# Expert MLP stage: up projection split across two PSUM banks, with weight splitting, transposes and evacuations re-ordered inside the tile loop

A Trainium2 kernel in raw Bass, reviewed for correctness before it was run.

## The reference

~~~python
import jax, jax.numpy as jnp
from jax import lax
import numpy as np
D_MODEL = 1024
BATCH = 1
SEQ = 4096
DEPTH = 1
CHUNK = 64
N_META = 16
WINDOW = 128
WIN_CHUNKS = WINDOW // CHUNK
HEAD_DIM = 64
N_Q_HEADS = 8
N_KV_HEADS = 2
Q_PER_KV = N_Q_HEADS // N_KV_HEADS
ATTN_WIDTH = N_Q_HEADS * HEAD_DIM
KV_WIDTH = N_KV_HEADS * HEAD_DIM
CONV_WIDTH = D_MODEL // 2
CONV_K = 3
N_BRANCH = 2
N_GROUPS = 4
EXPERTS_PER_GROUP = 8
N_EXPERTS = N_GROUPS * EXPERTS_PER_GROUP
TOP_K = 2
EXPERT_HIDDEN = D_MODEL // 2
LN_EPS = 1e-5
NEG_INF = -1e30
IN_WIDTHS = (ATTN_WIDTH, KV_WIDTH, KV_WIDTH, CONV_WIDTH, CONV_WIDTH, CONV_WIDTH, N_BRANCH * D_MODEL)
IN_COLS = sum(IN_WIDTHS)
IN_SPLITS = tuple(int(c) for c in np.cumsum(IN_WIDTHS)[:-1])
kernel_name = "hybrid_swa_sink_shortconv_hiermoe_deepnorm"
def _layernorm(x, g, b):
    xf = x.astype(jnp.float32)
    mu = jnp.mean(xf, axis=-1, keepdims=True)
    var = jnp.mean(jnp.square(xf - mu), axis=-1, keepdims=True)
    y = (xf - mu) * lax.rsqrt(var + LN_EPS) * g.astype(jnp.float32) + b.astype(jnp.float32)
    return y.astype(x.dtype)
def _alibi_slopes():
    s = 2.0 ** (-8.0 * (np.arange(N_Q_HEADS) + 1) / N_Q_HEADS)
    return jnp.asarray(s, dtype=jnp.float32).reshape(N_KV_HEADS, Q_PER_KV)
def _alibi_bias(qpos, kpos, valid):
    dist = jnp.abs(qpos[:, :, None] - kpos[:, None, :]).astype(jnp.float32)
    bias = -_alibi_slopes()[:, :, None, None, None] * dist
    return jnp.where(valid[:, None, :], bias, NEG_INF)
def _sink_attend(q, k, v, bias, sinks):
    s = jnp.einsum('bnqkgd,bnskd->bkgnqs', q.astype(jnp.float32), k.astype(jnp.float32))
    s = s * (HEAD_DIM ** -0.5) + bias
    sink = sinks.astype(jnp.float32).reshape(N_KV_HEADS, Q_PER_KV)[None, :, :, None, None, None]
    sink = jnp.broadcast_to(sink, s.shape[:-1] + (1,))
    p = jax.nn.softmax(jnp.concatenate([s, sink], axis=-1), axis=-1)[..., :-1]
    o = jnp.einsum('bkgnqs,bnskd->bnqkgd', p, v.astype(jnp.float32))
    return o.astype(q.dtype)
def _window_attention(q, k, v, sinks):
    B, L, _ = q.shape
    S = L - N_META
    nc = S // CHUNK
    q = q.reshape(B, L, N_KV_HEADS, Q_PER_KV, HEAD_DIM)
    k = k.reshape(B, L, N_KV_HEADS, HEAD_DIM)
    v = v.reshape(B, L, N_KV_HEADS, HEAD_DIM)
    qm, km, vm = q[:, :N_META], k[:, :N_META], v[:, :N_META]
    mpos = jnp.arange(N_META)
    bias_m = _alibi_bias(mpos[None], mpos[None], jnp.ones((1, N_META), dtype=bool))
    o_meta = _sink_attend(qm[:, None], km[:, None], vm[:, None], bias_m, sinks)[:, 0]
    qr = q[:, N_META:].reshape(B, nc, CHUNK, N_KV_HEADS, Q_PER_KV, HEAD_DIM)
    kr = k[:, N_META:].reshape(B, nc, CHUNK, N_KV_HEADS, HEAD_DIM)
    vr = v[:, N_META:].reshape(B, nc, CHUNK, N_KV_HEADS, HEAD_DIM)
    shifts = list(range(WIN_CHUNKS - 1, 0, -1))
    def _band(t, tm):
        pad = ((0, 0), (0, 0), (0, 0), (0, 0), (0, 0))
        parts = [jnp.broadcast_to(tm[:, None], (B, nc, N_META, N_KV_HEADS, HEAD_DIM))]
        for j in shifts:
            parts.append(jnp.pad(t, ((0, 0), (j, 0)) + pad[2:])[:, :nc])
        parts.append(t)
        return jnp.concatenate(parts, axis=2)
    kb, vb = _band(kr, km), _band(vr, vm)
    cidx = jnp.arange(nc)[:, None]
    cpos = N_META + cidx * CHUNK + jnp.arange(CHUNK)[None]
    kpos = jnp.concatenate([jnp.broadcast_to(mpos[None], (nc, N_META))]
                           + [cpos - j * CHUNK for j in shifts] + [cpos], axis=1)
    valid = jnp.concatenate([jnp.ones((nc, N_META), dtype=bool)]
                            + [jnp.broadcast_to(cidx >= j, (nc, CHUNK)) for j in shifts]
                            + [jnp.ones((nc, CHUNK), dtype=bool)], axis=1)
    o_real = _sink_attend(qr, kb, vb, _alibi_bias(cpos, kpos, valid), sinks)
    return jnp.concatenate([o_meta.reshape(B, N_META, ATTN_WIDTH),
                            o_real.reshape(B, S, ATTN_WIDTH)], axis=1)
def _causal_depthwise_conv(u, w):
    return lax.conv_general_dilated(u, w[:, None, :].astype(u.dtype), window_strides=(1,),
                                    padding=[(CONV_K - 1, 0)],
                                    dimension_numbers=('NWC', 'WIO', 'NWC'),
                                    feature_group_count=u.shape[-1])
def _mixer(h, w_in, sinks, conv_w, w_attn_out, w_conv_out, w_o):
    proj = h @ w_in
    q, k, v, cb, cc, ch, gates = jnp.split(proj, IN_SPLITS, axis=-1)
    y_attn = _window_attention(q, k, v, sinks) @ w_attn_out
    y_conv = (cb * _causal_depthwise_conv(cc * ch, conv_w)) @ w_conv_out
    g = jax.nn.sigmoid(gates.astype(jnp.float32)).astype(h.dtype)
    g_attn, g_conv = jnp.split(g, N_BRANCH, axis=-1)
    return (g_attn * y_attn + g_conv * y_conv) @ w_o
def _hier_moe(h, w_rg, b_rg, w_re, b_re, w_gate, w_up, w_down):
    B, L, D = h.shape
    xt = h.reshape(-1, D)
    T = xt.shape[0]
    g_prob = jax.nn.softmax((xt @ w_rg + b_rg).astype(jnp.float32), axis=-1)
    g_top, g_idx = lax.top_k(g_prob, 1)
    e_logits = (xt @ w_re + b_re).astype(jnp.float32).reshape(T, N_GROUPS, EXPERTS_PER_GROUP)
    sel = jnp.broadcast_to(g_idx[:, :, None], (T, 1, EXPERTS_PER_GROUP))
    e_in = jnp.take_along_axis(e_logits, sel, axis=1)[:, 0]
    e_top, e_loc = lax.top_k(e_in, TOP_K)
    weight = g_top * jax.nn.softmax(e_top, axis=-1)
    eid = (g_idx * EXPERTS_PER_GROUP + e_loc).reshape(-1)
    tok = jnp.repeat(jnp.arange(T), TOP_K)
    order = jnp.argsort(eid)
    sizes = jnp.bincount(eid, length=N_EXPERTS).astype(jnp.int32)
    tok_s = tok[order]
    xs = xt[tok_s]
    a = jax.nn.silu(lax.ragged_dot(xs, w_gate, sizes)) * lax.ragged_dot(xs, w_up, sizes)
    ys = lax.ragged_dot(a, w_down, sizes) * weight.reshape(-1)[order][:, None].astype(h.dtype)
    out = jnp.zeros_like(xt).at[tok_s].add(ys)
    return out.reshape(B, L, D)
def setup_inputs(seed: int = 0) -> dict:
    key = jax.random.key(seed)
    ks = jax.random.split(key, 24)
    f32 = jnp.float32
    beta = (8.0 * DEPTH) ** -0.25
    nrm = lambda k, shape, s: jax.random.normal(k, shape, f32) * s
    D = D_MODEL
    col_scale = np.ones((IN_COLS,), np.float32)
    v0 = ATTN_WIDTH + KV_WIDTH
    col_scale[v0:v0 + KV_WIDTH] = beta
    w_in = nrm(ks[2], (DEPTH, D, IN_COLS), D ** -0.5) * jnp.asarray(col_scale)
    return {
        "x": nrm(ks[0], (BATCH, SEQ, D), 1.0),
        "meta_tokens": nrm(ks[1], (N_META, D), 1.0),
        "ln0_g": 1.0 + nrm(ks[3], (D,), 0.02),
        "ln0_b": nrm(ks[4], (D,), 0.02),
        "w_in": w_in,
        "attn_sinks": nrm(ks[5], (DEPTH, N_Q_HEADS), 1.0),
        "conv_w": nrm(ks[6], (DEPTH, CONV_K, CONV_WIDTH), CONV_K ** -0.5),
        "w_attn_out": nrm(ks[7], (DEPTH, ATTN_WIDTH, D), beta * ATTN_WIDTH ** -0.5),
        "w_conv_out": nrm(ks[8], (DEPTH, CONV_WIDTH, D), beta * CONV_WIDTH ** -0.5),
        "w_o": nrm(ks[9], (DEPTH, D, D), beta * D ** -0.5),
        "ln1_g": 1.0 + nrm(ks[10], (DEPTH, D), 0.02),
        "ln1_b": nrm(ks[11], (DEPTH, D), 0.02),
        "w_router_group": nrm(ks[12], (DEPTH, D, N_GROUPS), D ** -0.5),
        "b_router_group": nrm(ks[13], (DEPTH, N_GROUPS), 0.01),
        "w_router_expert": nrm(ks[14], (DEPTH, D, N_EXPERTS), D ** -0.5),
        "b_router_expert": nrm(ks[15], (DEPTH, N_EXPERTS), 0.01),
        "w_exp_gate": nrm(ks[16], (DEPTH, N_EXPERTS, D, EXPERT_HIDDEN), D ** -0.5),
        "w_exp_up": nrm(ks[17], (DEPTH, N_EXPERTS, D, EXPERT_HIDDEN), D ** -0.5),
        "w_exp_down": nrm(ks[18], (DEPTH, N_EXPERTS, EXPERT_HIDDEN, D), beta * EXPERT_HIDDEN ** -0.5),
        "ln2_g": 1.0 + nrm(ks[19], (DEPTH, D), 0.02),
        "ln2_b": nrm(ks[20], (DEPTH, D), 0.02),
    }
def reference(x, meta_tokens, ln0_g, ln0_b, w_in, attn_sinks, conv_w, w_attn_out, w_conv_out,
              w_o, ln1_g, ln1_b, w_router_group, b_router_group, w_router_expert,
              b_router_expert, w_exp_gate, w_exp_up, w_exp_down, ln2_g, ln2_b):
    alpha = (2.0 * DEPTH) ** 0.25
    B = x.shape[0]
    meta = jnp.broadcast_to(meta_tokens[None].astype(x.dtype), (B, N_META, D_MODEL))
    h = _layernorm(jnp.concatenate([meta, x], axis=1), ln0_g, ln0_b)
    for l in range(DEPTH):
        mix = _mixer(h, w_in[l], attn_sinks[l], conv_w[l], w_attn_out[l], w_conv_out[l], w_o[l])
        h = _layernorm(alpha * h + mix, ln1_g[l], ln1_b[l])
        ffn = _hier_moe(h, w_router_group[l], b_router_group[l], w_router_expert[l],
                        b_router_expert[l], w_exp_gate[l], w_exp_up[l], w_exp_down[l])
        h = _layernorm(alpha * h + ffn, ln2_g[l], ln2_b[l])
    return h[:, N_META:]
_drawn_inputs = setup_inputs
def setup_inputs(seed=0):
    import zlib
    import numpy as np
    out = dict(_drawn_inputs(seed))
    spreads = {}
    factors = {'meta_tokens': 64.0,
     'attn_sinks': 33.031,
     'b_router_group': 27.268,
     'b_router_expert': 22.361,
     'ln2_g': 8.065,
     'ln2_b': 8.377,
     'w_attn_out': 4.239}
    for name, (base, spread) in spreads.items():
        noise = np.random.default_rng([zlib.crc32(name.encode()), seed]).standard_normal(out[name].shape)
        drawn = base * np.exp(spread * noise) if base else spread * noise
        out[name] = __import__('jax').numpy.asarray(drawn.astype(out[name].dtype))
    for name, factor in factors.items():
        out[name] = (out[name] * factor).astype(out[name].dtype)
    return out
~~~

## The kernel before

This version passed the check below.

Parts that the change does not touch are left out, as marked.

~~~python
import concourse.bass as bass
from concourse import mybir
from contextlib import ExitStack
import math
FP32 = mybir.dt.float32
F32R = mybir.dt.float32r
I32 = mybir.dt.int32
ALU = mybir.AluOpType
ACT = mybir.ActivationFunctionType
AX = mybir.AxisListType.X
P = 128
ALPHA = 2.0 ** 0.25
LN_EPS = 1e-5
NEG_INF = -1e30
CHUNK = 64
HEAD = 64
HEADS = 8
PAIRS = HEADS // 2
TAPS = 3
TOK = 512
TILES = TOK // P
def hold(eng, sem, value):
    eng.wait_ge(sem, value)
    eng.nop(nofuse=True)
def layernorm_stats(v, rows, x, stats, moments, ln_step, step0, ln_moments):
# ... lines 26 to 34 left out
def mixer(nc, t, x, w_in, w_attn_out, w_conv_out, w_o, h1, logits):
    D = x.shape[1]
    S = x.shape[0]
    KD = D // P
    BLOCKS = S // TOK
    AW = w_attn_out.shape[0]
    CW = w_conv_out.shape[0]
    KA, KC = AW // P, CW // P
    KVW = 128
    META = t["meta"].shape[0]
    PREV = META + CHUNK
    KEYS = PREV + P
    G, E = t["w_rg"].shape[1], t["w_re"].shape[1]
    L = G + E
# ... lines 49 to 64 left out
    N = len(strips)
    RAW = 5
# ... lines 67 to 70 left out
    UNITS = 2 * TILES
# ... lines 72 to 78 left out
    NOUT = len(outputs)
# ... lines 80 to 96 left out
    with ExitStack() as ctx:
        def sb(name, shape, dt=FP32):
            return ctx.enter_context(nc.sbuf_tensor(name, shape, dt))
        def sem(name):
            return ctx.enter_context(nc.semaphore(name))
# ... lines 102 to 162 left out
        banks = [ctx.enter_context(nc.psum_tensor(f"bank{i}", [P, TOK], FP32)) for i in range(8)]
# ... lines 164 to 166 left out
        with ExitStack() as c1, nc.Block() as block:
            def sem1(name):
                return c1.enter_context(nc.semaphore(name))
# ... lines 170 to 350 left out
        RT_AT = {MIX0 + i: i for i in range(TILES + 1)}
        LGT_AT, LG_AT = MIX0 + TILES + 1, MIX0 + TILES + 2
        X_AT = {MIX0 + 8 + i: i for i in range(TILES)}
        LN0_AT = {MIX0 + 8 + 3 * i: i for i in range(TILES)}
        HX_AT = {WO0 - 1 + i: i for i in range(2 * TILES)}
        LNS = 2 * TILES
# ... lines 357 to 361 left out
        with nc.Block() as block:
# ... lines 363 to 409 left out
            def _(a):
                def split_hi(b, s):
                    uses = raw_uses(s, b) if s < N else raw_uses(0, b + 1)
                    a.wait_ge(raw_in[s % RAW], uses)
                    a.wait_ge(strip_done, b * N + s + 1)
                    a.activation(w_hi[:, s % 2, :], raw[:, s % RAW, :], ACT.Copy).then_inc(hi_ready, 1)
                def take(b, s):
                    kind, i = strips[s]
# ... lines 418 to 441 left out
                with a.Fori(0, BLOCKS) as b:
                    for s, (kind, i) in enumerate(strips):
# ... lines 444 to 474 left out
                        if 1 <= n <= UNITS:
                            a.wait_ge(pT_ready, b * UNITS + n)
                            a.activation(pTa[:, (n - 1) % 2, :], tp[0][:, :], ACT.Copy).then_inc(pTa_taken, 1)
                            a.activation(pTb[0:PREV, (n - 1) % 2, :], tp[1][0:PREV, :], ACT.Copy)\
                             .then_inc(pTb_taken, 1)
                        if kind == "cb":
                            a.wait_ge(z_ready, b * KC + i + 1)
                            a.activation(zT_hi[:, i, :], work[3][:, 0:TOK], ACT.Copy).then_inc(zhi_ready, 1)
                        if kind == "out":
# ... lines 484 to 495 left out
            DVE_STEPS = 3 * UNITS + TILES + 2 * TILES + 4 * KC
            @block.vector
            def _(v):
# ... lines 499 to 523 left out
                v.tensor_tensor(w_lo[:, 0, :], raw[:, 0, :], w_hi[:, 0, :].bitcast(FP32), ALU.subtract)\
                 .then_inc(lo_ready, 1)
                with v.Fori(0, BLOCKS) as b:
                    steps = [0]
                    def link(ins):
                        steps[0] += 1
                        ins.then_inc(dve_step, 1)
                        v.wait_ge(dve_step, b * DVE_STEPS + steps[0])
                    def split_lo(s):
                        v.wait_ge(hi_ready, b * N + s + 1)
                        v.tensor_tensor(w_lo[:, s % 2, :], raw[:, s % RAW, :], w_hi[:, s % 2, :].bitcast(FP32),
                                        ALU.subtract).then_inc(lo_ready, 1)
                    def output(s, part=0):
                        n = out_no[(s, part)]
                        if strips[s][0] == "out" and part == 0:
# ... lines 539 to 547 left out
                    for s, (kind, i) in enumerate(strips):
# ... lines 549 to 597 left out
                        if s > CONV0 and strips[s - 1][0] == "cb":
                            i1 = strips[s - 1][1]
                            v.wait_ge(zhi_ready, b * KC + i1 + 1)
                            v.tensor_tensor(zT_lo[:, i1, :], work[3][:, 0:TOK], zT_hi[:, i1, :].bitcast(FP32),
                                            ALU.subtract).then_inc(zlo_ready, 1)
# ... lines 603 to 637 left out
                        if kind == "wo" and i % 4 == 3:
# ... lines 639 to 641 left out
                            for tt in range(TILES):
# ... lines 643 to 646 left out
                                part = h[:, tt, half * TOK:(half + 1) * TOK]
                                v.scalar_tensor_tensor(out=part, in0=part, scalar=ALPHA, in1=quad[tt][:, :],
                                                       op0=ALU.mult, op1=ALU.add).then_inc(wo_taken, 1)
                        if RT_AT.get(s, TILES) < TILES:
# ... lines 651 to 655 left out
                        if s in HX_AT:
                            q = HX_AT[s]
                            v.wait_ge(hx_hi, b * 2 * TILES + q + 1)
                            dst = (slice(None), slice(4 * (q % 2), 4 * (q % 2) + 4),
                                   slice((q // 2) * P, (q // 2 + 1) * P))
                            v.tensor_tensor(hT_lo[dst], tp[q % 2][:, :].rearrange("p (k c) -> p k c", k=4),
                                            hT_hi[dst].bitcast(FP32), ALU.subtract).then_inc(hx_lo, 1)
                    assert steps[0] == DVE_STEPS
# ... lines 664 to 681 left out
            def _(pe):
                def product(out, hi, lo, x_hi, x_lo, first, last):
                    pe.matmul(out, hi, x_hi, start=first, stop=False)
                    pe.matmul(out, hi, x_lo, start=False, stop=False)
                    return pe.matmul(out, lo, x_hi, start=False, stop=last)
                def router_rows(b, i):
                    pe.wait_ge(ln_done, b * LNS + i + 1)
                    for half, taken in ((0, rt_act), (1, rt_dve)):
                        if i:
                            pe.wait_ge(taken, b * TILES + i)
                        for k in range(4):
                            c = (4 * half + k) * P
                            mm = pe.transpose(tp[half][:, k * P:(k + 1) * P], h[:, i, c:c + P], ident[:, :])
                        mm.then_inc(rt_ready, 1)
                def router_product(b, i):
# ... lines 697 to 703 left out
                def router_logits(b):
                    hold(pe, lgT_taken, b + 1)
                    for i in range(TILES):
                        mm = pe.transpose(quad[1][:, i * L:(i + 1) * L], logitsT[0:L, i * P:(i + 1) * P],
                                          ident[0:L, 0:L])
                    mm.then_inc(lg_ready, 1)
                with pe.Fori(0, BLOCKS) as b:
                    pe.wait_ge(hx_lo, b * 2 * TILES + 1)
                    for s, (kind, i) in enumerate(strips):
                        n = s - CONV0
                        if s == CONV0:
                            taken = out_no[(s - 1, 0)]
                            pe.wait_ge(pj_taken[taken % 2], b * (NOUT // 2) + taken // 2 + 2)
                            for tt in range(TILES):
                                mm = pe.transpose(tp[0][:, tt * KVW:(tt + 1) * KVW],
                                                  vT[:, CHUNK + tt * P:CHUNK + (tt + 1) * P], ident[:, :])
                            mm.then_inc(v_ready, 1)
                            pe.wait_ge(vbt_ready, b + 1)
                            for tt in range(TILES):
                                mm = pe.transpose(tp[1][0:PREV, tt * KVW:(tt + 1) * KVW], vBT[:, tt, :], ident[:, :])
                            mm.then_inc(v_ready, 1)
                            pe.wait_ge(carried, b + 1)
                            pe.wait_ge(wo_taken, b * 2 * TILES + 1)
                        if 0 <= n < UNITS:
# ... lines 728 to 730 left out
                            for q in range(2):
                                for g in range(2):
                                    rows = slice(g * HEAD, (g + 1) * HEAD)
                                    qh = qT[rows, 2 * half + q, tt * P:(tt + 1) * P]
                                    mm = pe.matmul(quad[g][:, q * KEYS:(q + 1) * KEYS], qh, kT[rows, tt, :],
                                                   start=True, stop=True)
                            mm.then_inc(s_ready, 1)
                        pe.wait_ge(lo_ready, b * N + RAW + s + 1)
                        if kind == "out" and i == 0:
                            pe.wait_ge(oTlo_ready, b * TILES + TILES)
                            pe.wait_ge(zlo_ready, b * KC + KC)
                        if kind == "wo":
                            half, kk = i // 4, i % 4
# ... lines 744 to 747 left out
                            for tt in range(TILES):
                                if half == 1 and kk == 0:
                                    pe.wait_ge(wo_taken, b * 2 * TILES + tt + 2)
                                toks = slice(tt * P, (tt + 1) * P)
                                for k in range(2):
                                    w = slice(k * TOK, (k + 1) * TOK)
                                    mm = product(quad[tt][:, :], mT_hi[:, 2 * kk + k, toks], mT_lo[:, 2 * kk + k, toks],
                                                 w_hi[:, s % 2, w], w_lo[:, s % 2, w],
                                                 kk == 0 and k == 0, kk == 3 and k == 1)
                                if tt == TILES - 1:
                                    mm.then_inc(strip_done, 1)
                                elif kk == 3:
                                    mm.then_inc(wo_ready, 1)
                        else:
                            if kind == "out":
                                parts = [(oT_hi, oT_lo, 0, KA), (zT_hi, zT_lo, KA, KC)]
                            else:
                                parts = [(hT_hi, hT_lo, 0, KD)]
                            for part, (x_hi, x_lo, k0, ks) in enumerate(parts):
                                no = out_no[(s, part)]
                                pe.wait_ge(pj_taken[no % 2], b * (NOUT // 2) + no // 2 + 1)
                                for k in range(ks):
                                    w = slice((k0 + k) * P, (k0 + k + 1) * P)
                                    mm = product(pj[no % 2][:, :], w_hi[:, s % 2, w], w_lo[:, s % 2, w],
                                                 x_hi[:, k, :], x_lo[:, k, :], k == 0, k == ks - 1)
                                mm.then_inc(strip_done if part == len(parts) - 1 else branch_ready, 1)
                        if n >= 4 and n % 2 == 0 and (n - 4) // 2 < TILES:
                            tt = (n - 4) // 2
                            pe.wait_ge(o_taken, b * TILES + tt + 1)
                            if tt:
                                pe.wait_ge(oTlo_ready, b * TILES + tt)
                            for k in range(KA):
                                mm = pe.transpose(quad[3][:, k * P:(k + 1) * P], o_rows[:, k * P:(k + 1) * P],
                                                  ident[:, :])
                            mm.then_inc(oT_ready, 1)
                        if 2 <= n <= UNITS + 1:
                            tt, half, buf = (n - 2) // 2, n % 2, n % 2
                            pe.wait_ge(pTa_taken, b * UNITS + n - 1)
                            pe.wait_ge(pTb_taken, b * UNITS + n - 1)
                            if half == 0 and tt:
                                pe.wait_ge(o_taken, b * TILES + tt)
                            for q in range(4):
# ... lines 790 to 792 left out
                                out = quad[2][:, head * HEAD:(head + 1) * HEAD]
                                cols = slice(g * HEAD, (g + 1) * HEAD)
                                pe.matmul(out, pTb[0:PREV, buf, q * P:(q + 1) * P], v_before[0:PREV, tt, cols],
                                          start=True, stop=False)
# ... lines 797 to 800 left out
                        if 1 <= n <= UNITS:
# ... lines 802 to 808 left out
                            for q in range(4):
                                pe.transpose(tp[0][:, q * P:(q + 1) * P], prob[:, buf, q, PREV:KEYS], ident[:, :])
                                mm = pe.transpose(tp[1][0:PREV, q * P:(q + 1) * P], prob[:, buf, q, 0:PREV],
                                                  ident[:, :])
                            mm.then_inc(pT_ready, 1)
                        if s in RT_AT:
# ... lines 815 to 823 left out
                        if s in HX_AT:
# ... lines 825 to 828 left out
                            for k in range(4):
                                c = (4 * (q % 2) + k) * P
                                mm = pe.transpose(tp[q % 2][:, k * P:(k + 1) * P], xs[:, q // 2, c:c + P], ident[:, :])
                            mm.then_inc(hx_ready, 1)
                pe.wait_ge(hx_lo, BLOCKS * 2 * TILES + 1)
# ... lines 834 to 838 left out
def route(nc, t, logits, keep):
    NT = logits.shape[1]
    G, E = t["w_rg"].shape[1], t["w_re"].shape[1]
    EG = E // G
    L = G + E
    slot1, slot2, weight1, weight2, slot_token, bounds, slot_tiles = keep
    MT = slot_tiles
    with ExitStack() as ctx:
        def sb(name, shape, dt=FP32):
            return ctx.enter_context(nc.sbuf_tensor(name, shape, dt))
        def sem(name):
            return ctx.enter_context(nc.semaphore(name))
# ... lines 851 to 869 left out
        OH = 8
        hot_lo, hot_hi = sb("r_hot_lo", [P, OH, P]), sb("r_hot_hi", [P, OH, MT])
        ranks = [ctx.enter_context(nc.psum_tensor(f"r_rank{i}", [P, TOK], FP32)) for i in range(2)]
        totals = [ctx.enter_context(nc.psum_tensor(f"r_totals{i}", [P, TOK], FP32)) for i in range(2)]
# ... lines 874 to 878 left out
        places_ready, lo_made, hi_made, hi_made_dve, listed_up, hots_used = (
            sem("r_places_ready"), sem("r_lo_made"), sem("r_hi_made"), sem("r_hi_made_dve"), sem("r_listed_up"), sem("r_hots_used"))
        def number_tile(eng, j, made):
            if j >= OH:
                eng.wait_ge(hots_used, j - OH + 1)
            eng.tensor_scalar(hot_hi[:, j % OH, :], count_up[:, 0:MT], tile_of[:, j:j + 1],
                              token[:, j % NT:j % NT + 1], ALU.is_equal, ALU.mult).then_inc(made, 1)
        with nc.Block() as block:
# ... lines 887 to 914 left out
            def _(v):
# ... lines 916 to 922 left out
                def over(ap, n):
                    return ap.unsqueeze(2).to_broadcast([P, NT, n])
                def first_best(values, best, n, hot):
                    link(v.tensor_tensor(tie[:, :, 0:n], values, over(best[:, :], n), ALU.is_equal))
                    link(v.tensor_tensor(tie[:, :, 0:n], tie[:, :, 0:n],
                                         desc[:, E - n:E].unsqueeze(1).to_broadcast([P, NT, n]), ALU.mult))
# ... lines 929 to 971 left out
                v.tensor_scalar(bounds[:, 2, 0:E - 1], upto[:, 0:E - 1], -1.0, None, ALU.add)
                v.memset(bounds[:, 2, E - 1:E], MT)
                v.tensor_scalar(bounds[:, 3, :], upto[:, E - 1:E].to_broadcast([P, E]), -16.0, 16.0 * MT,
                                ALU.mult, ALU.add)
                link(v.tensor_scalar(first[:, :], first[:, :], float(P), None, ALU.mult))
                for q in range(2):
                    part = slice(q * half, (q + 1) * half)
                    link(v.tensor_tensor(earlier[:, part, :], earlier[:, part, :],
                                         ranks[q][:, :].rearrange("p (t e) -> p t e", e=E), ALU.add))
                link(v.tensor_tensor(earlier[:, :, :], earlier[:, :, :],
                                     first[:, :].unsqueeze(1).to_broadcast([P, NT, E]), ALU.add))
                for q, hot in enumerate((hot1, hot2)):
                    link(v.tensor_tensor(hot[:, :, :], hot[:, :, :], earlier[:, :, :], ALU.mult))
                    link(v.tensor_reduce(slot_f[:, q, :], hot[:, :, :], AX, ALU.add))
# ... lines 986 to 1001 left out
                v.wait_ge(listed_up, 1)
                v.tensor_copy(slot_token[:, :], ranks[0][:, 0:MT])
            @block.tensor
            def _(pe):
# ... lines 1006 to 1012 left out
                for j in range(2 * NT):
                    pe.wait_ge(lo_made, j + 1)
                    pe.wait_ge(hi_made, j // 3 + 1)
                    if j:
                        pe.wait_ge(hi_made_dve, j - j // 3)
                    mm = pe.matmul(ranks[0][:, 0:MT], hot_lo[:, j % OH, :], hot_hi[:, j % OH, :],
                                   start=(j == 0), stop=(j == 2 * NT - 1))
                    if j < 2 * NT - 1:
                        mm.then_inc(hots_used, 1)
                mm.then_inc(listed_up, 1)
def experts(nc, t, h1, ys, keep):
    D = h1.shape[1]
    E, _, F = t["w_gate"].shape
    KD, KF = D // P, F // P
    slot1, slot2, weight1, weight2, slot_token, bounds, MT = keep
    GC = KD * F // D
    CH = 3 * GC
    KC = KD // GC
    def chunk(e, c):
        if c < 2 * GC:
            w, j = (t["w_gate"], c) if c < GC else (t["w_up"], c - GC)
            return w[bass.ds(e, 1), j * KC * P:(j + 1) * KC * P, :].rearrange("o (k p) n -> p (o k) n", p=P)
        j = c - 2 * GC
        return t["w_down"][bass.ds(e, 1), j * P:(j + 1) * P, :].rearrange("o p n -> p (o n)")
    with ExitStack() as ctx:
        def sb(name, shape, dt=FP32):
            return ctx.enter_context(nc.sbuf_tensor(name, shape, dt))
        def sem(name):
            return ctx.enter_context(nc.semaphore(name))
        raw = sb("e_raw", [P, CH, D])
        w_hi, w_lo = sb("e_w_hi", [P, CH, D], F32R), sb("e_w_lo", [P, CH, D], F32R)
        rows = sb("e_rows", [P, D])
        xT_hi, xT_lo = sb("e_xT_hi", [P, KD, P], F32R), sb("e_xT_lo", [P, KD, P], F32R)
        act = sb("e_act", [P, F])
        prod = sb("e_prod", [P, F])
        aT_hi, aT_lo = sb("e_aT_hi", [P, KF, P], F32R), sb("e_aT_lo", [P, KF, P], F32R)
        y = sb("e_y", [P, D])
        index = sb("e_index", [P, 1], I32)
        filler = sb("e_filler", [P, D])
        ident = sb("e_ident", [P, P])
        bank = [ctx.enter_context(nc.psum_tensor(f"e_bank{i}", [P, TOK], FP32)) for i in range(8)]
        gate_p, up_p, aT_p, tp, yp = bank[0], bank[1], bank[2:4], bank[4:6], bank[6:8]
        raw_in = [sem(f"e_raw_in{c}") for c in range(CH)]
        hi_ready, lo_ready = sem("e_hi_ready"), sem("e_lo_ready")
        gate_ready = sem("e_gate_ready")
        up_ready = sem("e_up_ready")
        act_ready = sem("e_act_ready")
        prod_ready = sem("e_prod_ready")
        aT_up, aT_himade, a_ready = sem("e_aT_up"), sem("e_aT_himade"), sem("e_a_ready")
        rows_in, index_set = sem("e_rows_in"), sem("e_index_set")
        t_ready = sem("e_t_ready")
        t_hi, t_lo = sem("e_t_hi"), sem("e_t_lo")
        y_ready = sem("e_y_ready")
        y_act, y_dve = sem("e_y_act"), sem("e_y_dve")
        y_out = sem("e_y_out")
        filled = sem("e_filled")
        ident_ready = sem("e_ident_ready")
        def tiles_of(eng, e):
            return [eng.value_load(bounds[0:1, q, bass.ds(e, 1)], min_val=0, max_val=top)
                    for q, top in ((0, MT - 1), (1, MT - 1), (2, MT))]
        with nc.Block() as block:
            @block.sync
            def _(sp):
                def load(e, c):
                    dst = raw[:, c, :]
                    if c < 2 * GC:
                        dst = dst.rearrange("p (k n) -> p k n", k=KC)
                    sp.dma_start(dst, chunk(e, c)).then_inc(raw_in[c], 16)
                for c in range(CH):
                    load(0, c)
                def stores(e):
                    lo, hi, _ = tiles_of(sp, e)
                    with sp.Fori(lo, hi) as g:
                        hold(sp, y_act, g + 2)
                        hold(sp, y_dve, g + 2)
                        sp.dma_start(ys[bass.ds(g * P, P), :], y[:, :]).then_inc(y_out, 16)
                with sp.Fori(0, E - 1) as e:
                    for c in range(CH):
                        hold(sp, lo_ready, e * CH + c + 1)
                        load(e + 1, c)
                    stores(e)
                stores(E - 1)
                total = sp.value_load(bounds[0:1, 1, E - 1:E], min_val=1, max_val=MT - 1)
                hold(sp, y_out, total * 16 + 16)
            @block.gpsimd
            def _(po):
                po.memset(filler[:, :], 0.0)
                po.memset(ident[:, :], 0.0).then_inc(ident_ready, 1)
                po.wait_ge(ident_ready, 1)
                po.affine_select(out=ident[:, :], in_=ident[:, :], compare_op=ALU.not_equal, fill=1.0, base=0,
                                 pattern=[[-1, P]], channel_multiplier=1).then_inc(ident_ready, 1)
                total = po.value_load(bounds[0:1, 1, E - 1:E], min_val=1, max_val=MT - 1)
                unfilled = po.value_load(bounds[0:1, 3, 0:1], min_val=16, max_val=16 * MT)
                def gather(g):
                    hold(po, t_ready, g * 2 + 2)
                    po.tensor_copy(index[:, :], slot_token[:, bass.ds(g, 1)]).then_inc(index_set, 1)
                    hold(po, index_set, g + 1)
                    po.indirect_dma_start(out=rows[:, :], out_offset=None, in_=h1[:, :],
                                          in_offset=bass.IndirectOffsetOnAxis(ap=index[:, 0:1], axis=0))\
                      .then_inc(rows_in, 16)
                    hold(po, rows_in, g * 16 + 16)
                with po.Fori(0, total + 1) as g:
                    gather(g)
                with po.Fori(total, MT) as g:
                    po.dma_start(ys[bass.ds(g * P, P), :], filler[:, :]).then_inc(filled, 16)
                hold(po, filled, unfilled)
            @block.scalar
            def _(a):
                def evacuate(count):
                    for half in range(2):
                        a.wait_ge(t_ready, count + half + 1)
                        a.activation(xT_hi[:, 4 * half:4 * half + 4, :],
                                     tp[half][:, :].rearrange("p (k c) -> p k c", k=4), ACT.Copy).then_inc(t_hi, 1)
                def split_hi(e, c):
                    a.wait_ge(raw_in[c], e * 16 + 16)
                    a.activation(w_hi[:, c, :], raw[:, c, :], ACT.Copy).then_inc(hi_ready, 1)
                for c in range(GC):
                    a.wait_ge(raw_in[c], 16)
                    a.activation(w_hi[:, c, :], raw[:, c, :], ACT.Copy).then_inc(hi_ready, 1)
                evacuate(2)
                with a.Fori(0, E) as e:
                    lo, hi, swap = tiles_of(a, e)
                    a.wait_ge(up_ready, lo + 1)
                    for c in range(GC, 2 * GC):
                        split_hi(e, c)
                    a.wait_ge(y_ready, lo * 2 + 2)
                    for c in range(2 * GC, CH):
                        split_hi(e, c)
                    with a.Fori(lo, hi) as g:
                        a.wait_ge(gate_ready, g + 1)
                        a.activation(act[:, :], gate_p[:, :], ACT.Silu).then_inc(act_ready, 1)
                        with a.If(g == swap):
                            for c in range(GC):
                                split_hi(e + 1, c)
                        for j in range(KF):
                            a.wait_ge(aT_up, g * KF + j + 1)
                            a.activation(aT_hi[:, j, :], aT_p[j % 2][:, 0:P], ACT.Copy).then_inc(aT_himade, 1)
                        evacuate(g * 2 + 4)
                        a.wait_ge(y_ready, g * 2 + 3)
                        a.wait_ge(y_out, g * 16 + 16)
                        a.activation(y[:, 0:TOK], yp[0][:, :], ACT.Copy).then_inc(y_act, 1)
            @block.vector
            def _(v):
                def evacuate(hi_count):
                    for half in range(2):
                        v.wait_ge(t_hi, hi_count + half + 1)
                        part = slice(4 * half, 4 * half + 4)
                        v.tensor_tensor(xT_lo[:, part, :], tp[half][:, :].rearrange("p (k c) -> p k c", k=4),
                                        xT_hi[:, part, :].bitcast(FP32), ALU.subtract).then_inc(t_lo, 1)
                def split_lo(e, c):
                    v.wait_ge(hi_ready, e * CH + c + 1)
                    v.tensor_tensor(w_lo[:, c, :], raw[:, c, :], w_hi[:, c, :].bitcast(FP32), ALU.subtract)\
                     .then_inc(lo_ready, 1)
                v.sem_inc(up_ready, 1)
                v.sem_inc(act_ready, 1)
                v.sem_inc(t_ready, 2)
                v.sem_inc(y_ready, 2)
                v.sem_inc(y_act, 1)
                v.sem_inc(y_dve, 1)
                v.sem_inc(y_out, 16)
                for c in range(GC):
                    split_lo(0, c)
                evacuate(0)
                with v.Fori(0, E) as e:
                    lo, hi, swap = tiles_of(v, e)
                    for c in range(GC, CH):
                        split_lo(e, c)
                    with v.Fori(lo, hi) as g:
                        with v.If(g == swap):
                            for c in range(GC):
                                split_lo(e + 1, c)
                        v.wait_ge(act_ready, g + 2)
                        v.wait_ge(up_ready, g + 2)
                        for j in range(KF):
                            part = slice(j * P, (j + 1) * P)
                            v.tensor_tensor(prod[:, part], up_p[:, part], act[:, part], ALU.mult).then_inc(prod_ready, 1)
                        for j in range(KF):
                            v.wait_ge(aT_himade, g * KF + j + 1)
                            v.tensor_tensor(aT_lo[:, j, :], aT_p[j % 2][:, 0:P], aT_hi[:, j, :].bitcast(FP32),
                                            ALU.subtract).then_inc(a_ready, 1)
                        evacuate(g * 2 + 2)
                        v.wait_ge(y_ready, g * 2 + 4)
                        v.wait_ge(y_out, g * 16 + 16)
                        v.tensor_copy(y[:, TOK:2 * TOK], yp[1][:, :]).then_inc(y_dve, 1)
            @block.tensor
            def _(pe):
                def product(out, hi, lo, x_hi, x_lo, first, last):
                    pe.matmul(out, hi, x_hi, start=first, stop=False)
                    pe.matmul(out, hi, x_lo, start=False, stop=False)
                    return pe.matmul(out, lo, x_hi, start=False, stop=last)
                def transposes(rows_count):
                    pe.wait_ge(rows_in, rows_count)
                    for half in range(2):
                        for k in range(4):
                            c = (4 * half + k) * P
                            mm = pe.transpose(tp[half][:, k * P:(k + 1) * P], rows[:, c:c + P], ident[:, :])
                        mm.then_inc(t_ready, 1)
                pe.wait_ge(ident_ready, 2)
                transposes(16)
                with pe.Fori(0, E) as e:
                    lo, hi, _ = tiles_of(pe, e)
                    with pe.Fori(lo, hi) as g:
                        pe.wait_ge(t_lo, g * 2 + 2)
                        pe.wait_ge(act_ready, g + 1)
                        for out, c0, ready in ((gate_p, 0, gate_ready), (up_p, GC, up_ready)):
                            for k in range(KD):
                                c = c0 + k // KC
                                w = slice((k % KC) * F, (k % KC + 1) * F)
                                if k % KC == 0:
                                    pe.wait_ge(lo_ready, e * CH + c + 1)
                                mm = product(out[:, :], xT_hi[:, k, :], xT_lo[:, k, :], w_hi[:, c, w], w_lo[:, c, w],
                                             k == 0, k == KD - 1)
                            mm.then_inc(ready, 1)
                        transposes(g * 16 + 32)
                        pe.wait_ge(y_act, g + 1)
                        pe.wait_ge(y_dve, g + 1)
                        for q in range(KF + 1):
                            if q < KF:
                                pe.wait_ge(prod_ready, g * KF + q + 1)
                                part = slice(q * P, (q + 1) * P)
                                pe.transpose(aT_p[q % 2][:, 0:P], prod[:, part], ident[:, :]).then_inc(aT_up, 1)
                            if q:
                                j = q - 1
                                pe.wait_ge(lo_ready, e * CH + 2 * GC + j + 1)
                                pe.wait_ge(a_ready, g * KF + j + 1)
                                for half in range(2):
                                    w = slice(half * TOK, (half + 1) * TOK)
                                    mm = product(yp[half][:, :], aT_hi[:, j, :], aT_lo[:, j, :],
                                                 w_hi[:, 2 * GC + j, w], w_lo[:, 2 * GC + j, w], j == 0, j == KF - 1)
                                    if j == KF - 1:
                                        mm.then_inc(y_ready, 1)
def combine(nc, t, h1, ys, out, keep):
    S, D = out.shape
    NT = S // P
    slot1, slot2, weight1, weight2, slot_token, bounds, MT = keep
    RING = 4
    with ExitStack() as ctx:
        def sb(name, shape, dt=FP32):
            return ctx.enter_context(nc.sbuf_tensor(name, shape, dt))
        def sem(name):
            return ctx.enter_context(nc.semaphore(name))
        y1, y2 = sb("c_y1", [P, RING, D]), sb("c_y2", [P, RING, D])
        h = sb("c_h", [P, RING, D])
        gain, shift = sb("c_gain", [P, D]), sb("c_bias", [P, D])
        stats, moments, rstd = sb("c_stats", [P, 2, 6]), sb("c_moments", [P, RING, 2]), sb("c_rstd", [P, RING, 1])
        minus_half = sb("c_minus_half", [P, 1])
        index = sb("c_index", [P, RING, 2], I32)
        consts_in = sem("c_consts_in")
        h_in = [sem(f"c_h_in{i}") for i in range(RING)]
        y_in = [sem(f"c_y_in{i}") for i in range(RING)]
        stored = [sem(f"c_stored{i}") for i in range(RING)]
        index_set, summed = sem("c_index_set"), sem("c_summed")
        scaled_h, sum1 = sem("c_scaled_h"), sem("c_sum1")
        ln_step, ln_moments, ln_rstd, ln_gained, ln_done = (
            sem("c_ln_step"), sem("c_ln_moments"), sem("c_ln_rstd"), sem("c_ln_gained"), sem("c_ln_done"))
        half_set = sem("c_half_set")
        with nc.Block() as block:
# ... lines 1270 to 1299 left out
            def _(po):
                def gather(i, u):
                    n = i * RING + u
                    hold(po, summed, n + 1)
                    for q, slot in enumerate((slot1, slot2)):
                        po.tensor_copy(index[:, u, q:q + 1], slot[:, bass.ds(n, 1)]).then_inc(index_set, 1)
                    hold(po, index_set, n * 2 + 2)
                    for q, y in enumerate((y1, y2)):
                        po.indirect_dma_start(out=y[:, u, :], out_offset=None, in_=ys[:, :],
                                              in_offset=bass.IndirectOffsetOnAxis(ap=index[:, u, q:q + 1], axis=0))\
# ... lines 1310 to 1370 left out
def encoder_block(nc, x, meta_tokens, ln0_g, ln0_b, w_in, attn_sinks, conv_w, w_attn_out, w_conv_out, w_o,
# ... lines 1372 to 1374 left out
    S, D = x2.shape
    E = w_router_expert.shape[2]
    NT = S // P
# ... lines 1378 to 1383 left out
    h1 = nc.dram_tensor("h1_rows", [TOK + S, D], FP32).ap()
    ys = nc.dram_tensor("expert_rows", [slot_tiles * P, D], FP32).ap()
    with ExitStack() as ctx:
        def sb(name, shape, dt=FP32):
            return ctx.enter_context(nc.sbuf_tensor(name, shape, dt))
# ... lines 1389 to 1396 left out
_INS = ["x", "meta_tokens", "ln0_g", "ln0_b", "w_in", "attn_sinks", "conv_w", "w_attn_out", "w_conv_out", "w_o",
        "ln1_g", "ln1_b", "w_router_group", "b_router_group", "w_router_expert", "b_router_expert",
        "w_exp_gate", "w_exp_up", "w_exp_down", "ln2_g", "ln2_b"]
def kernel(**inputs):
# ... lines 1401 to 1406 left out
    for name in _INS:
        a = _np.ascontiguousarray(inputs[name])
        arrays[f"in_{name}_dram"] = a
        args.append(nc.dram_tensor(f"in_{name}_dram", a.shape, _mybir.dt.from_np(a.dtype), kind="ExternalInput").ap())
    shape = arrays["in_x_dram"].shape
    args.append(nc.dram_tensor("out_0_dram", shape, _mybir.dt.float32, kind="ExternalOutput").ap())
# ... lines 1413 to 1416 left out
~~~

## The change

The change shortens stalls in each expert tile. The up projection is computed in two 256-column halves, the second reusing the gate's PSUM bank once Silu has consumed it, so the Vector engine can multiply the first half while the PE computes the second. Splitting the down-projection weights moves from before the tile loop into the expert's first tile. Row transposes and their evacuation are slotted between the transposes of the activated product, so the engines have less idle time.

~~~diff
--- before.py
+++ after.py
@@ -1050,9 +1050,10 @@
         index = sb("e_index", [P, 1], I32)
         filler = sb("e_filler", [P, D])
         ident = sb("e_ident", [P, P])
         bank = [ctx.enter_context(nc.psum_tensor(f"e_bank{i}", [P, TOK], FP32)) for i in range(8)]
-        gate_p, up_p, aT_p, tp, yp = bank[0], bank[1], bank[2:4], bank[4:6], bank[6:8]
+        gate_p, aT_p, tp, yp = bank[0], bank[2:4], bank[4:6], bank[6:8]
+        up_p = (bank[1], bank[0])
         raw_in = [sem(f"e_raw_in{c}") for c in range(CH)]
         hi_ready, lo_ready = sem("e_hi_ready"), sem("e_lo_ready")
         gate_ready = sem("e_gate_ready")
         up_ready = sem("e_up_ready")
@@ -1066,11 +1067,11 @@
         y_act, y_dve = sem("e_y_act"), sem("e_y_dve")
         y_out = sem("e_y_out")
         filled = sem("e_filled")
         ident_ready = sem("e_ident_ready")
-        def tiles_of(eng, e):
+        def tiles_of(eng, e, values=2):
             return [eng.value_load(bounds[0:1, q, bass.ds(e, 1)], min_val=0, max_val=top)
-                    for q, top in ((0, MT - 1), (1, MT - 1), (2, MT))]
+                    for q, top in ((0, MT - 1), (1, MT - 1), (2, MT))[0:values]]
         with nc.Block() as block:
             @block.sync
             def _(sp):
                 def load(e, c):
@@ -1080,9 +1081,9 @@
                     sp.dma_start(dst, chunk(e, c)).then_inc(raw_in[c], 16)
                 for c in range(CH):
                     load(0, c)
                 def stores(e):
-                    lo, hi, _ = tiles_of(sp, e)
+                    lo, hi = tiles_of(sp, e)
                     with sp.Fori(lo, hi) as g:
                         hold(sp, y_act, g + 2)
                         hold(sp, y_dve, g + 2)
                         sp.dma_start(ys[bass.ds(g * P, P), :], y[:, :]).then_inc(y_out, 16)
@@ -1130,25 +1131,27 @@
                     a.wait_ge(raw_in[c], 16)
                     a.activation(w_hi[:, c, :], raw[:, c, :], ACT.Copy).then_inc(hi_ready, 1)
                 evacuate(2)
                 with a.Fori(0, E) as e:
-                    lo, hi, swap = tiles_of(a, e)
-                    a.wait_ge(up_ready, lo + 1)
+                    lo, hi, swap = tiles_of(a, e, 3)
+                    a.wait_ge(up_ready, lo * 2 + 1)
                     for c in range(GC, 2 * GC):
-                        split_hi(e, c)
-                    a.wait_ge(y_ready, lo * 2 + 2)
-                    for c in range(2 * GC, CH):
                         split_hi(e, c)
                     with a.Fori(lo, hi) as g:
                         a.wait_ge(gate_ready, g + 1)
                         a.activation(act[:, :], gate_p[:, :], ACT.Silu).then_inc(act_ready, 1)
+                        with a.If(g == lo):
+                            a.wait_ge(y_ready, g * 2 + 2)
+                            for c in range(2 * GC, CH):
+                                split_hi(e, c)
                         with a.If(g == swap):
                             for c in range(GC):
                                 split_hi(e + 1, c)
                         for j in range(KF):
+                            if j == 2:
+                                evacuate(g * 2 + 4)
                             a.wait_ge(aT_up, g * KF + j + 1)
                             a.activation(aT_hi[:, j, :], aT_p[j % 2][:, 0:P], ACT.Copy).then_inc(aT_himade, 1)
-                        evacuate(g * 2 + 4)
                         a.wait_ge(y_ready, g * 2 + 3)
                         a.wait_ge(y_out, g * 16 + 16)
                         a.activation(y[:, 0:TOK], yp[0][:, :], ACT.Copy).then_inc(y_act, 1)
             @block.vector
@@ -1173,25 +1176,38 @@
                 for c in range(GC):
                     split_lo(0, c)
                 evacuate(0)
                 with v.Fori(0, E) as e:
-                    lo, hi, swap = tiles_of(v, e)
-                    for c in range(GC, CH):
+                    lo, hi, swap = tiles_of(v, e, 3)
+                    for c in range(GC, 2 * GC):
                         split_lo(e, c)
                     with v.Fori(lo, hi) as g:
-                        with v.If(g == swap):
-                            for c in range(GC):
-                                split_lo(e + 1, c)
+                        with v.If(g == lo):
+                            for c in range(2 * GC, 2 * GC + 2):
+                                split_lo(e, c)
                         v.wait_ge(act_ready, g + 2)
-                        v.wait_ge(up_ready, g + 2)
+                        for half in range(2):
+                            if half:
+                                with v.If(g == lo):
+                                    for c in range(2 * GC + 2, CH):
+                                        split_lo(e, c)
+                                with v.If(g == swap):
+                                    for c in range(GC - 1):
+                                        split_lo(e + 1, c)
+                            v.wait_ge(up_ready, g * 2 + half + 2)
+                            for j in range(half * KF // 2, (half + 1) * KF // 2):
+                                part = slice(j * P, (j + 1) * P)
+                                v.tensor_tensor(prod[:, part], up_p[half][:, part], act[:, part], ALU.mult)\
+                                 .then_inc(prod_ready, 1)
                         for j in range(KF):
-                            part = slice(j * P, (j + 1) * P)
-                            v.tensor_tensor(prod[:, part], up_p[:, part], act[:, part], ALU.mult).then_inc(prod_ready, 1)
-                        for j in range(KF):
+                            if j == 2:
+                                evacuate(g * 2 + 2)
+                            if j == KF - 1:
+                                with v.If(g == swap):
+                                    split_lo(e + 1, GC - 1)
                             v.wait_ge(aT_himade, g * KF + j + 1)
                             v.tensor_tensor(aT_lo[:, j, :], aT_p[j % 2][:, 0:P], aT_hi[:, j, :].bitcast(FP32),
                                             ALU.subtract).then_inc(a_ready, 1)
-                        evacuate(g * 2 + 2)
                         v.wait_ge(y_ready, g * 2 + 4)
                         v.wait_ge(y_out, g * 16 + 16)
                         v.tensor_copy(y[:, TOK:2 * TOK], yp[1][:, :]).then_inc(y_dve, 1)
             @block.tensor
@@ -1209,39 +1225,49 @@
                         mm.then_inc(t_ready, 1)
                 pe.wait_ge(ident_ready, 2)
                 transposes(16)
                 with pe.Fori(0, E) as e:
-                    lo, hi, _ = tiles_of(pe, e)
+                    lo, hi = tiles_of(pe, e)
                     with pe.Fori(lo, hi) as g:
                         pe.wait_ge(t_lo, g * 2 + 2)
-                        pe.wait_ge(act_ready, g + 1)
-                        for out, c0, ready in ((gate_p, 0, gate_ready), (up_p, GC, up_ready)):
+                        columns = slice(0, F)
+                        for part, (out, c0, ready) in enumerate(((gate_p, 0, gate_ready), (up_p[0], GC, up_ready),
+                                                                 (up_p[1], GC, up_ready))):
+                            if part:
+                                columns = slice((part - 1) * F // 2, part * F // 2)
+                            if part == 2:
+                                pe.wait_ge(act_ready, g + 2)
                             for k in range(KD):
                                 c = c0 + k // KC
-                                w = slice((k % KC) * F, (k % KC + 1) * F)
-                                if k % KC == 0:
+                                w = slice((k % KC) * F + columns.start, (k % KC) * F + columns.stop)
+                                if k % KC == 0 and part < 2:
                                     pe.wait_ge(lo_ready, e * CH + c + 1)
-                                mm = product(out[:, :], xT_hi[:, k, :], xT_lo[:, k, :], w_hi[:, c, w], w_lo[:, c, w],
-                                             k == 0, k == KD - 1)
+                                mm = product(out[:, columns], xT_hi[:, k, :], xT_lo[:, k, :], w_hi[:, c, w],
+                                             w_lo[:, c, w], k == 0, k == KD - 1)
                             mm.then_inc(ready, 1)
+                        def product_transposed(q):
+                            pe.wait_ge(prod_ready, g * KF + q + 1)
+                            if q >= 2:
+                                pe.wait_ge(a_ready, g * KF + q - 1)
+                            pe.transpose(aT_p[q % 2][:, 0:P], prod[:, q * P:(q + 1) * P], ident[:, :])\
+                              .then_inc(aT_up, 1)
+                        product_transposed(0)
+                        product_transposed(1)
                         transposes(g * 16 + 32)
+                        product_transposed(2)
                         pe.wait_ge(y_act, g + 1)
                         pe.wait_ge(y_dve, g + 1)
-                        for q in range(KF + 1):
-                            if q < KF:
-                                pe.wait_ge(prod_ready, g * KF + q + 1)
-                                part = slice(q * P, (q + 1) * P)
-                                pe.transpose(aT_p[q % 2][:, 0:P], prod[:, part], ident[:, :]).then_inc(aT_up, 1)
-                            if q:
-                                j = q - 1
-                                pe.wait_ge(lo_ready, e * CH + 2 * GC + j + 1)
-                                pe.wait_ge(a_ready, g * KF + j + 1)
-                                for half in range(2):
-                                    w = slice(half * TOK, (half + 1) * TOK)
-                                    mm = product(yp[half][:, :], aT_hi[:, j, :], aT_lo[:, j, :],
-                                                 w_hi[:, 2 * GC + j, w], w_lo[:, 2 * GC + j, w], j == 0, j == KF - 1)
-                                    if j == KF - 1:
-                                        mm.then_inc(y_ready, 1)
+                        for j in range(KF):
+                            if j == 1:
+                                product_transposed(3)
+                            pe.wait_ge(lo_ready, e * CH + 2 * GC + j + 1)
+                            pe.wait_ge(a_ready, g * KF + j + 1)
+                            for half in range(2):
+                                w = slice(half * TOK, (half + 1) * TOK)
+                                mm = product(yp[half][:, :], aT_hi[:, j, :], aT_lo[:, j, :],
+                                             w_hi[:, 2 * GC + j, w], w_lo[:, 2 * GC + j, w], j == 0, j == KF - 1)
+                                if j == KF - 1:
+                                    mm.then_inc(y_ready, 1)
 def combine(nc, t, h1, ys, out, keep):
     S, D = out.shape
     NT = S // P
     slot1, slot2, weight1, weight2, slot_token, bounds, MT = keep
~~~

## The check

The check is the build for the chip, then a run in the instruction-level simulator with its race detector on. The run must end, and the outputs must be finite and agree with the reference within bounds. The ways it can end:

A. it passes
B. a data race: two accesses to the same memory (SBUF, PSUM or DRAM) that nothing orders, a PSUM bank conflict among them
C. a semaphore race: a wait that different increments can meet, or an increment or clear that is not ordered with a wait and can change what the wait sees
D. deadlock or hang: instructions wait on each other for ever, whether the build finds the cycle, the simulator stops, or the run times out
E. NaN or inf turns up in an output or on the way
F. wrong values: finite, but they differ from the reference by more than the check allows
G. a read of memory that was never written or still holds another tile's data, or an access out of bounds
H. the build refuses the kernel: no space, an operand or instruction that the hardware rules do not allow, or a check of the builder such as low-precision accumulation
I. the chip stops the program with an error

## The review, before the run

Constants: KD=8, KF=4, F=512, GC=4, CH=12, KC=2.

**Bank 0, used for both gate and up (least trusted).**
- The PE writes the gate there, ACT reads it for Silu, the PE writes up columns 256:512, and Vector reads those.
- The second PE write follows `pe.wait_ge(act_ready, g + 2)`. `act_ready` is seeded with 1 and rises once per tile, so this means Silu of tile g is done.
- The next tile's gate overwrites bank 0 only after `product_transposed(3)` has waited for `prod_ready` 4g+4. Vector's reads are then finished.
- `start=True` here clears the whole bank's written bits, but the gate group is complete and consumed by then.
- Vector reads bank 1 at columns 0:256 (j=0,1) and bank 0 at 256:512 (j=2,3). The unwritten half of bank 1 is never read.

**`up_ready`.** It is seeded with 1 and gains 2 per tile. Vector waits for 2g+2 and 2g+3. ACT's `lo * 2 + 1` means both halves of every earlier tile are done, so the up weights may be overwritten. Part 2 skips `lo_ready`, which part 1 already met.

**Order of `hi_ready` and `lo_ready`.** The waits count in chunk order.
- ACT makes 4–7 before the loop, 8–11 at `g == lo`, then 0–3 of e+1 at `g == swap`.
- Vector makes 4–7, then 8,9, then 10,11, then 0–2 of e+1, then 3 of e+1.
- Order holds even when lo equals swap.
- An expert with no tile would break the counts. It already did before the change, because the next gate is split only at `g == swap`.

**Weight overwrite.** Down chunks follow `a.wait_ge(y_ready, g * 2 + 2)` with seed 2, so all earlier down products are done. Gate chunks follow `gate_ready` g+1. Each `w_lo` write follows `hi_ready`, so it inherits this order. `raw` is reloaded only after `lo_ready`.

**`aT_p` banks.** q=2 waits for `a_ready` 4g+1 and q=3 for 4g+2, exactly the previous readers of those banks. The next tile's q=0,1 follow the PE's waits for 4g+3 and 4g+4.

**`tp`, `xT`, `rows`.** The row transposes still follow all gate and up matmuls in PE order, so `t_ready` 2g+5 and 2g+6 cover the reads of `xT_hi` and `xT_lo`. `t_lo` 2g+2 at tile start covers `tp`. ACT and Vector both evacuate at j==2, so those counts are unchanged.

**`act`, `prod`, `aT_hi`, `aT_lo`.** Each is rewritten only after a PE signal issued behind the last use in the previous tile.

**`yp`, `y`.** The PE waits for `y_act` and `y_dve` g+1 before j=0. The stores are unchanged.

**Deadlock trace for one tile.**
- The gate needs chunks 0–3, split in the previous swap tile. Silu follows, then ACT's splits, which need only tile g-1's down products and loaded `raw`.
- Vector's 8,9 splits need those ACT splits and no later PE step. The first-half products then release transposes 0 and 1.
- The row transposes come before ACT reaches its j==2 evacuation.
- Transpose 2 needs `a_ready` 4g+1, from Vector j=0. Vector reaches it after splits already made on ACT and after `up_ready` 2g+3, which the PE gave earlier.
- Transpose 3 needs `a_ready` 4g+2, from j=1, which does not wait for transpose 3.

**Sync queue.** It waits for `lo_ready` of chunk 11 before `stores(e)`. That chunk is now split in tile lo, before anything that needs tile lo's store. With a single-tile expert, `load(e + 1, 0..3)` needs only the earlier gate splits.

**Build.** `g == lo` has the form of the existing `g == swap`, and `b * UNITS + n - 1` already shows subtraction in a wait value. PE and SP unpack two values, ACT and Vector three. A wait expression first evaluated inside an `If` is a slight lowering risk.

**Numerics.** Each output column sums the same products in the same order.

Chances: A 0.88, B 0.03, C 0.02, D 0.03, E 0.003, F 0.015, G 0.007, H 0.012, I 0.003.

Forecast: A

## The result

The version passed the check.

## Which parts matter

Each of these was run through the same check:

- the change without its part at lines 1134 to 1139 (from `lo, hi, swap = tiles_of(a, e)`) of the kernel before: was refused by the build ("ValueError: not enough values to unpack (expected 3, got 2) /   line 1442, in kernel: encoder_block(nc, *args) /   line 1424, in encoder_block: experts(nc, t, h1, ys, keep)")
- the change without its part at lines 1177 to 1189 (from `lo, hi, swap = tiles_of(v, e)`) of the kernel before: was refused by the build ("ValueError: not enough values to unpack (expected 3, got 2) /   line 1425, in kernel: encoder_block(nc, *args) /   line 1407, in encoder_block: experts(nc, t, h1, ys, keep)")
- the change without its part at lines 1193 to 1243 (from `evacuate(g * 2 + 2)`) of the kernel before: was refused by the build ("ValueError: not enough values to unpack (expected 3, got 2) /   line 1430, in kernel: encoder_block(nc, *args) /   line 1412, in encoder_block: experts(nc, t, h1, ys, keep)")

## Why

The version passed, so the new order holds in the simulator. The three runs with a part left out do not test that order. Each was refused by the build with "not enough values to unpack (expected 3, got 2)". They show only that the new default `values=2` in `tiles_of` and the unpacking sites must change together. The rest is read from the code; the slips named below were not run.

**Bank 0, gate then second up half.** The PE writes the gate, ACT reads it in the Silu, and the PE writes columns 256:512 of `up_p[1]`.
- `pe.wait_ge(act_ready, g + 2)` stands before that second write. `act_ready` is seeded with 1 and gains one per tile, so g + 2 means this tile's Silu is complete. The old value g + 1 in this place would be met by the previous tile's Silu, and the PE could write under ACT's read.
- The old wait at tile start could go, because the wait inside the previous tile already reached the same count.
- The next gate write comes after `product_transposed(3)` has met `prod_ready` 4g+4, so Vector has read both up banks.
- The Trainium skill's PSUM page says that a matmul which opens a group clears the written bits of the whole bank on the 32-partition quadrants that it writes, here all four. The gate group is finished and consumed by then, so no open sum is lost.

**`up_ready`.** It now rises twice per tile on a seed of 1. `a.wait_ge(up_ready, lo * 2 + 1)` therefore covers every up matmul of earlier tiles before chunks 4 to 7 of `w_hi` are replaced. Left at `lo + 1`, its own count would no longer cover them for any lo above 0, though ACT's `a.wait_ge(y_ready, g * 2 + 3)` in the previous tile is also met only after that tile's up matmuls in PE order. Vector's waits, 2g+2 and 2g+3, match the two halves.

**`aT_p`.** Four transposes share two banks. The old loop kept them apart through its interleaved waits on `a_ready`. The new `pe.wait_ge(a_ready, g * KF + q - 1)` does so explicitly: q=2 waits for 4g+1 and q=3 for 4g+2, the last readers of those banks. Without it, the PE could write a bank that ACT or Vector still reads.

**Split order.** `hi_ready` and `lo_ready` are plain counts, so both engines must go through the chunks in one order. ACT does 4–7, 8–11, then 0–3 of the next expert. Vector does 4–7, 8–9, 10–11, then 0–2 and 3. The order is the same when `swap` equals `lo`. The down chunks wait for `a.wait_ge(y_ready, g * 2 + 2)`, which covers every earlier down product.

**Progress around the row transposes.** On ACT and Vector, `if j == 2:` puts the evacuation ahead of their work on the third piece. On the PE, `transposes(g * 16 + 32)` stands ahead of the third product transpose and of all the down products. The rows come from the gather of the next tile, which holds `t_ready` 2g+4, a count reached before tile g starts its matmuls. Had the row transposes stood after the down products, ACT would wait in its evacuation before making `aT_hi` for j=2. The PE would wait on `a_ready` for j=2 before reaching the transposes, and neither could go on.

**Numerics.** Each up column still sums the same three products over the same k in the same order; only the column range of each matmul changed.

The evidence does not settle three things. No run tests any one wait alone. The pass covers the tile counts of the checked inputs, and the lines that fill rows 0 and 1 of `bounds` are left out. An expert with no tile would upset the counts before and after the change. Nothing shown measures a gain in time.

## On a chip

The Trainium skill's PSUM page says that two engines on one bank and quadrant at once raise an error and can corrupt data on the chip. Bank 0 now passes between PE, ACT and Vector within one tile, and only the semaphores read from the code keep them apart there. Whether the new order is faster on a chip, and whether F32R products round there as in the simulator, rests on nothing shown.

## The review in hindsight

The forecast was right. The deciding step was the bank 0 chain: `act_ready` g + 2 before the second up half, then `prod_ready` 4g+4 before the next gate, each counted with its seed. The count of the split order and the `a_ready` numbers for the two `aT_p` banks closed the next risks.

There is one real gap. The deadlock trace says "The row transposes come before ACT reaches its j==2 evacuation." These are two engines, so code position alone does not show that. The step needed the gather leg: `transposes(g * 16 + 32)` waits for `rows_in`, and `hold(po, t_ready, g * 2 + 2)` in the gather of the next tile asks for 2g+4, which is reached before the tile's matmuls. The conclusion stands, but this wait was not worked out.

## What to carry to other kernels

When a PSUM bank gets a second use inside one trip, count with the seeds the wait before each new write against the last reader of the old contents, the next trip included. When a semaphore comes to rise twice per trip, recompute every wait on it on every engine. When work moves between a loop and its preamble, write out the chunk order on both engines that share a counting semaphore. A run that fails at build for a helper's changed return length says nothing about synchronisation.
